# A change to a kernel

A Trainium2 kernel in raw Bass. Each change is traced through the code before it is run; then its result is given, and at the end why.

## The inputs

From the reference program:

~~~python
D_MODEL = 1024
BATCH = 1
SEQ = 512
DEPTH = 1
CHUNK = 64
POOL_WIDTH = D_MODEL // 2
POOL_GROUPS = 4
POOL_GROUP_DIM = POOL_WIDTH // POOL_GROUPS
POOL_WINDOWS = (2, 4, 8, 16)
CONV_WIDTH = D_MODEL // 2
CONV_K = 31
D_FF = 4 * D_MODEL
IN_COLS = POOL_WIDTH + 2 * CONV_WIDTH + 2 * D_MODEL
EPS = 1e-6
NSA_HEADS = 8
NSA_KV_GROUPS = 2
NSA_HPG = NSA_HEADS // NSA_KV_GROUPS
NSA_HEAD_DIM = 64
N_NSA_BRANCH = 3
CMP_LEN = 32
CMP_STRIDE = 16
CMP_HIDDEN = 128
SLC_LEN = 64
SLC_TOPK = 16
WINDOW = 512
Q_BLOCK = 128
FORCE_SCORE = 1.0e4
GLA_HEADS = 4
GLA_DK = 64
GLA_DV = 128
GLA_GATE_RANK = 16
GLA_GATE_TAU = 16.0
GLA_CHUNK = 64
ROPE_THETA = 500000.0
ROPE_DIM = NSA_HEAD_DIM // 4
D_FF_2 = (8 * D_MODEL + 3 * 256 - 1) // (3 * 256) * 256
NEG_INF = -1e30
NSA_Q_COLS = NSA_HEADS * NSA_HEAD_DIM
NSA_KV_COLS = N_NSA_BRANCH * 2 * NSA_KV_GROUPS * NSA_HEAD_DIM
NSA_GATE_COLS = NSA_HEADS * N_NSA_BRANCH
GLA_QK_COLS = GLA_HEADS * GLA_DK
GLA_V_COLS = GLA_HEADS * GLA_DV
def setup_inputs(seed=0):
    out = dict(first_inputs(seed))
    for name, value in second_inputs(seed + 1).items():
        if name != "x":
            out[name + "_2"] = value
    return out
def setup_inputs(seed=0):
    import zlib
    import numpy as np
    out = dict(_drawn_inputs(seed))
    spreads = {}
    factors = {'conv_b': 2.851,
     'conv_ln_b': 5.95,
     'norm_mix_2': 6.48,
     'cmp_pe_k_2': 8.0,
     'cmp_pe_v_2': 38.038,
     'cmp_k_w1_2': 3.97,
     'cmp_k_w2_2': 4.038,
     'gla_gate_b_2': 5.708,
     'gla_norm_2': 8.0,
     'norm_ffn_2': 17.057}
    for name, (base, spread) in spreads.items():
        noise = np.random.default_rng([zlib.crc32(name.encode()), seed]).standard_normal(out[name].shape)
        drawn = base * np.exp(spread * noise) if base else spread * noise
        out[name] = jnp.asarray(drawn.astype(out[name].dtype))
    for name, factor in factors.items():
        out[name] = (out[name] * factor).astype(out[name].dtype)
    return out
~~~

## The kernel

This version passes the check below. Parts that the changes do not touch are left out, as marked.

~~~python
import numpy as np
import concourse.bass as bass
from concourse import mybir
from contextlib import ExitStack
P = 128
T = 512
D = 1024
KT = D // P
TT = T // P
POOL_G = 4
CONV_K = 31
CONV_C = 512
CC = CONV_C // P
EPS = 1e-6
SLAB = 256
HEADS, HD = 8, 64
# ... lines 17 to 33 left out
class Count:
    def __init__(self, sem):
        self.sem, self.n, self.extra = sem, 0, 0
    def inc(self, ins):
        self.n += 1
        ins.then_inc(self.sem, 1)
    def wait(self, eng, back=0):
        eng.wait_ge(self.sem, self.n - back + self.extra)
# ... lines 42 to 78 left out
def build(nc, a, out):
    f32, f32r, bf16 = mybir.dt.float32, mybir.dt.float32r, mybir.dt.bfloat16
    ALU, ACT, AX = mybir.AluOpType, mybir.ActivationFunctionType, mybir.AxisListType
    ADD, SUB, MUL, MAX = ALU.add, ALU.subtract, ALU.mult, ALU.max
    def at(name, shape, dt, kb):
        return nc.alloc_sbuf_tensor_at(name, [P] + shape, dt, offset=16512 + int(kb * KB))
    def f(ap):
        return ap.bitcast(f32)
# ... lines 87 to 92 left out
    CB = 96
    IDENT = at("ident", [P], f32, CB)
# ... lines 95 to 106 left out
    SB = 105
# ... lines 108 to 111 left out
    R1 = 119.5
# ... lines 113 to 140 left out
    G = [nc.alloc_psum_tensor(f"gemm{i}", [P, T], f32) for i in range(4)]
    M = [nc.alloc_psum_tensor(f"misc{i}", [P, T], f32) for i in range(4)]
    ctx = ExitStack()
    sems = {}
    def S(name):
        if name not in sems:
            sems[name] = ctx.enter_context(nc.semaphore(name))
        return sems[name]
    raw_ready = [S(f"raw_ready{i}") for i in range(RING)]
    evac = [S(f"evacuated{i}") for i in range(4)]
    PH, s_at, b_at = {}, 0, 0
    for name, n, bps in [("in", 14, 2), ("pool_out", 2, 4), ("conv_out", 2, 4), ("wo", 4, 2)] + \
            [("up0", 4, 2), ("up1", 4, 2), ("down0", 4, 2), ("up2", 4, 2), ("down1", 4, 2), ("up3", 4, 2),
             ("down2", 4, 2), ("down3", 4, 2)] + \
            [("small", 1, 1), ("gla", 6, 2), ("nsa", 5, 2), ("merge_b", 4, 2), ("merge_a", 4, 2), ("branch2", 4, 4), ("wout", 4, 2),
             ("fup0", 8, 2), ("fup1", 8, 2), ("fdown0", 4, 2), ("fup2", 6, 2), ("fdown1", 4, 2), ("fdown2", 4, 2)]:
        PH[name] = (s_at, n, b_at, bps)
        s_at, b_at = s_at + n, b_at + n * bps
    N_SLABS = s_at
    BLOCKS_BEFORE = []
# ... lines 161 to 167 stand in the diff
        return raw_ready[SLOT[s]], 16 * sum(PIECES[x] for x in range(s + 1) if x not in EARLY and SLOT[x] == SLOT[s])
    def wide(t):
        return t[:].rearrange("p k c -> p (k c)").rearrange("p (k c) -> p k c", c=2 * SLAB)
    def evac_at(m, i=0, per=0):
        return evac[m % 4], m // 4 + 2 + i * (per // 4)
    EARLY = {PH["up0"][0] + 1: 0, PH["up0"][0] + 2: 1, PH["small"][0]: 2}
    EARLY_RAW, EARLY_HI, EARLY_LO = UPRAW + [SMRAW], UPHI + [SMHI], UPLO + [SMLO]
    RING_SLABS = [s for s in range(N_SLABS) if s not in EARLY]
# ... lines 176 to 189 left out
    def tiles(ap):
        return ap.rearrange("(k p) c -> p k c", p=P)
# ... lines 192 to 196 left out
    ONEB, GTH, GATES = at("one", [1], f32, CB + 8), at("gate_tanh_small", [TT, 24], f32, CB + 8.125), at("gates", [TT, 24], f32, CB + 8.5)
# ... lines 198 to 214 left out
    KTOK = at("k_tokens", [TT, GLA_H * GLA_DK], f32, SB + 4)
    VS = [at(f"v_stage{i}", [T], f32, SB + 10 + 2 * i) for i in range(2)]
    QR, QT = at("q_raw", [4, T], f32, R1 + 66), at("q_rope", [4, T], f32, R1 + 32)
    KR, VT = at("k_rope", [2, T], f32, R1 + 74), at("v_tokens", [2, TT, P], f32, R1 + 78)
    RAWC = at("kv_cmp_raw", [2, T], f32, R1 + 82)
# ... lines 220 to 241 stand in the diff
    ROOT_TOK, RSTD_TOK = at("out_root", [TT], f32, SB + 12), at("out_rstd", [TT], f32, SB + 12.5)
    OUT_BANKS = M[0:3] + [G[(PH["fdown2"][2] + k) % 4] for k in (7, 4, 5, 6)] + M[0:1]
    read = [S(f"misc_read{i}") for i in range(4)]
    STEPS = 8 * TT
    SCORE = [M[0:2], G[2:4]]
    GATE_FIRST, GATE_LAST = 12, 16
    GATE_DONE = [GATE_FIRST + (8 * 24 - GATE_FIRST - GATE_LAST) * n // (2 * STEPS) for n in range(2 * STEPS + 1)]
    BLOCK_STEP = [next((n // 2 for n in range(2 * STEPS) if GATE_DONE[n + 1] >= 24 * (bl + 1)), STEPS) for bl in range(8)]
# ... lines 250 to 253 left out
    def _(sp):
        for t in range(TT):
            sp.dma_start(XTOK[:, t, :], a["x"][0, t * P:(t + 1) * P, :]).then_inc(S(f"x_loaded{t}"), 16)
        def load(s, pieces):
            assert len(pieces) == PIECES[s]
            if s in EARLY:
                if s == PH["small"][0]:
                    sp.wait_ge(S("fhi_ready"), 4 * KT)
                else:
                    sp.wait_ge(S("block_full"), PH["wo"][2])
                for dst, src in pieces:
                    sp.dma_start(dst, src).then_inc(S(f"up_raw_ready{EARLY[s]}"), 16)
                return
            if s in PREV:
                sp.wait_ge(S("lo_done"), PREV[s] + 1)
            for dst, src in pieces:
                sp.dma_start(dst, src).then_inc(raw_ready[SLOT[s]], 16)
        def halves(s, w, k0, c0, kts=KT):
            h, raw = kts // 2, raw_of(s)
# ... lines 273 to 278 left out
        for c in range(CC):
            raw = raw_of(c)
# ... lines 281 to 296 left out
        w_2 = tiles(a["w_in_2"][0])
        s0 = PH["small"][0]
        raw = raw_of(s0)
        load(s0, [(raw[:, :, 0:32], w_2[:, :, C2_LR:C2_LR + 32]),
                  (raw[:, :, 32:P], w_2[:, :, C2_GATE:C2_GATE + 96])])
        for j, c0 in enumerate((C2_QG, C2_KG, C2_VG, C2_VG + SLAB, C2_RG, C2_RG + SLAB,
                                C2_KV, C2_KV + SLAB, C2_KV + 2 * SLAB)):
            load(s0 + 1 + j, halves(s0 + 1 + j, w_2, 0, c0))
        for j in range(2):
            raw = raw_of(s0 + 10 + j)
            load(s0 + 10 + j, [(raw[:, :, :].rearrange("p k (b g d) -> p k b g d", b=2, g=2)[:, :, b, g, :],
                                w_2[:, :, g * 4 * HD + (2 * j + b) * HD:g * 4 * HD + (2 * j + b + 1) * HD])
                               for b in range(2) for g in range(2)])
        s0 = PH["merge_b"][0]
# ... lines 311 to 322 stand in the diff
            s0, n = PH[name][0:2]
            for i in range(n // 2):
                for j, w in enumerate((w_g, w_u)):
                    load(s0 + j + 2 * i, halves(s0 + j + 2 * i, w, 0, c0 + SLAB * i))
        gate_up("fup0", 0)
# ... lines 328 to 341 left out
    def _(pe):
        def gemm(s, m, kts, col0, hi, lo, ready=None):
            pe.wait_ge(evac[m % 4], m // 4 + 1)
            bank, first = G[m % 4], True
# ... lines 346 to 353 left out
        def slab(s, hi, lo, kts=range(KT), ready=None):
            pe.wait_ge(S("lo_done"), s + 1)
# ... lines 356 to 361 left out
        def first_slab(s, blocks, hi_base, lo_base):
# ... lines 363 to 366 left out
            for w in (hi_of, lo_of):
                if w is lo_of:
                    pe.wait_ge(S("lo_done"), s + 1)
# ... lines 370 to 398 left out
        nc.tensor.transpose(M[1][:, 0:N_ROWS], ROWS_T[0:N_ROWS, :], IDENT[0:N_ROWS, 0:N_ROWS]).then_inc(S("rows_transposed"), 1)
        nc.tensor.transpose(M[2][:, 0:CONV_K * CC], CROWS_T[0:CONV_K * CC, :], IDENT[0:CONV_K * CC, 0:CONV_K * CC]).then_inc(S("rows_transposed"), 1)
# ... lines 401 to 420 left out
        pe.wait_ge(S("lo_done"), s + 1)
# ... lines 422 to 428 left out
        def half_depth(name, j, hi, lo, first=0, count=4):
            s0, _, b0, _ = PH[name]
            pe.wait_ge(S("lo_done"), s0 + j + 1)
# ... lines 432 to 500 left out
        misc = [Count(x) for x in read]
        def take(b):
            if misc[b].n or misc[b].extra:
                misc[b].wait(pe)
            misc[b].n += 1
            return M[b]
        hlo = H2
        s0, _, m0, _ = PH["small"]
# ... lines 509 to 571 left out
        def half(j, b):
            s = s0 + j
            m = BLOCKS_BEFORE[s] + b
            if b == 0:
                pe.wait_ge(S("lo_done"), s + 1)
# ... lines 577 to 595 left out
        misc[0].wait(pe)
        misc[1].wait(pe)
        for j in range(2):
            bank = take(2 + j)
# ... lines 600 to 606 left out
        misc[2].wait(pe)
        misc[3].wait(pe)
# ... lines 609 to 623 left out
        for hd in range(GLA_H):
            pe.wait_ge(S("gla_sq_ready"), hd + 1)
            bank = take(0) if hd == 0 else bank
            nc.tensor.matmul(bank[32 * hd:32 * hd + 32, :], INV[128][:, 0:32], SQH[hd], start=True, stop=True).then_inc(S("gla_mean"), 1)
        gate_block(2)
        pe.wait_ge(S("gla_rstd"), 1)
        for hd in range(GLA_H):
# ... lines 631 to 634 left out
        for n in range(6):
# ... lines 636 to 638 left out
            nc.tensor.matmul(take(n % 4)[:], ROT[:], x, start=True, stop=True).then_inc(S("rotated"), 1)
# ... lines 640 to 644 left out
        for kv in range(2):
            bank = take(2 + kv)
# ... lines 647 to 652 left out
        bank = take(0)
        for g in range(2):
            mm = nc.tensor.matmul(bank[64 * g:64 * g + 64, 0:N_CMP], W2[0][:], HX[0][:, 32 * g:32 * g + N_CMP], start=True, stop=True)
        mm.then_inc(S("kc_full"), 1)
        pe.wait_ge(S("hidden_ready"), 2)
        bank = take(1)
        for g in range(2):
            mm = nc.tensor.matmul(bank[0:32, 64 * g:64 * g + 64], HX[1][:, 32 * g:32 * g + 32], W2[1][:], start=True, stop=True)
        mm.then_inc(S("vc_full"), 1)
        misc[0].wait(pe)
        pe.wait_ge(S("masks_ready"), 1)
        banks = take(2), take(3)
        for g in range(2):
            nc.tensor.matmul(banks[g][:].rearrange("p (t h n) -> p t h n", h=4, n=32), IDENTB[:],
                             CMPMB[:].unsqueeze(2).broadcast_to([P, TT, 4, 32]), start=True, stop=False)
        for t in range(TT):
            for q in range(4):
                o = P * t + 32 * q
                for g in range(2):
                    mm = nc.tensor.matmul(banks[g][:, o:o + N_CMP], QR[64 * g:64 * g + 64, q, t * P:(t + 1) * P],
                                          KC[64 * g:64 * g + 64, 0:N_CMP], start=False, stop=t == TT - 1 and q == 3)
# ... lines 674 to 693 stand in the diff
                bl, kt, n = x // 24, x % 24 // 3, x % 3
                m, s = mM + bl, sM + bl // 2
                if x % 48 == 0:
                    pe.wait_ge(S("lo_done"), s + 1)
                if x % 24 == 0:
                    if bl < 2:
                        for b in range(mM - 4, mM):
                            if b % 4 == bl:
                                pe.wait_ge(*evac_at(b))
                    else:
                        pe.wait_ge(*evac_at(m - 2))
                w, y = ((hi_of, HHI), (hi_of, HLO), (lo_of, HHI))[n]
                mm = nc.tensor.matmul(G[bl % 2][:], w(s)[:, kt, P * (bl % 2):P * (bl % 2) + P], y[:, kt, :],
                                      start=x % 24 == 0, stop=x % 24 == 23)
# ... lines 708 to 714 stand in the diff
            for g in range(2):
                nc.tensor.matmul(banks[g][:, w:w + P], IDENTB[:], CAUSB[:], start=True, stop=False)
            if t:
                for g in range(2):
                    rows = slice(64 * g, 64 * g + 64)
                    nc.tensor.matmul(banks[g][:, 0:w], QT[rows, q, w:w + P], KR[rows, i, 0:w], start=False, stop=False)
            for g in range(2):
                rows = slice(64 * g, 64 * g + 64)
# ... lines 723 to 740 stand in the diff
        misc[1].wait(pe)
        scores(0)
        for b in range(mM - 4, mM):
            if b % 4 >= 2:
                pe.wait_ge(*evac_at(b))
        scores(1)
# ... lines 747 to 774 stand in the diff
            pe.wait_ge(S("lo_done"), s0 + j + 1)
            for b in range(4):
                hi, lo = ((OAHI, OALO), (OBHI, OBLO))[b % 2]
                gemm(s0 + j, b0 + 4 * j + b, range(4 * (b % 2), 4 * (b % 2) + 4), P * (b // 2), h(hi), h(lo))
        run("wout", h(HHI), h(HLO), ready=h_ready(H2 + KT))
        fbase = H2 + 2 * KT
        s0, _, b0, _ = PH["fup0"]
        pe.wait_ge(S("lo_done"), s0 + 1)
# ... lines 783 to 817 left out
    def _(act):
# ... lines 819 to 828 left out
        def split_hi(s):
            if s < N_SLABS:
# ... lines 831 to 833 left out
                nc.scalar.activation(part(hi_of(s), s), part(raw_of(s), s), ACT.Copy).then_inc(S("hi_done"), 1)
        def full(m, i=0, per=0):
            act.wait_ge(S("block_full"), m + 1 + i * per)
        def h_hi(base):
            for k in range(KT):
                act.wait_ge(S("hs_ready"), base + k + 1)
                nc.scalar.activation(HHI[:, k, :], HN[:, k, :], ACT.Copy).then_inc(S("hhi_ready"), 1)
# ... lines 841 to 855 left out
        for t in range(TT):
# ... lines 857 to 859 left out
            nc.scalar.activation(XSQ[:], XTOK[:, t, :], ACT.Square, accum_out=SUM4[:, t:t + 1]).then_inc(S("x_squared"), 1)
        act.wait_ge(S("x_squared"), TT)
        root.inc(nc.scalar.activation(ROOT4[:], SUM4[:], ACT.Sqrt, scale=1.0 / D, bias=EPSB[:]))
        for k in range(4):
            act.wait_ge(S("x_transposed"), k + 1)
            nc.scalar.activation(XT[:, k, :], G[k][:], ACT.Copy).then_inc(evac[k], 1)
        split_hi(0)
        h_hi(0)
        def merge_gate(j, m, i):
            full(m, i, 4)
            nc.scalar.activation(GT[:, j + (m - j - 12) + 4 * i, :], G[m % 4][:], ACT.Tanh, scale=0.5).then_inc(evac[m % 4], 1)
        for c in range(CC):
# ... lines 872 to 876 left out
            nc.scalar.activation(SG[c % 2][:], G[m % 4][:], ACT.Tanh, scale=0.5).then_inc(evac[m % 4], 1)
# ... lines 878 to 926 left out
        s0, _, b0, _ = PH["wo"]
# ... lines 928 to 995 left out
        s0, _, m0, _ = PH["small"]
        A_, same = nc.scalar.activation, Count(S("scalar_step"))
# ... lines 998 to 1009 left out
        for j in range(2):
            same.wait(act, 1)
            same.inc(A_(SQ[j][:], SQ[j][:], ACT.Exp, scale=-1.0))
        for j in range(2):
            same.wait(act, 1 - j)
            A_(HS[j][:], SQ[j][:], ACT.Ln, bias=ONEB[:]).then_inc(S("softplus_ready"), 1)
# ... lines 1016 to 1018 left out
        for hd in range(2):
            copy_out(m0 + 5 + hd, VS[hd][:])
        split(5)
        def v_out(hd):
            act.wait_ge(S("v_T"), hd + 1)
            A_(VG[:, :, hd, :], M[hd][:].rearrange("p (c d) -> p c d", d=P), ACT.Copy).then_inc(read[hd], 1)
        for hd in range(2):
            v_out(hd)
        for hd in range(2):
            copy_out(m0 + 7 + hd, VS[hd][:])
        split(6)
        def r_out(hd):
            full(m0 + 9 + hd)
            A_(RG[:, hd, :], G[(m0 + 9 + hd) % 4][:], ACT.Tanh, scale=0.5).then_inc(S("r_tanh"), 1)
        def level(l):
            for j in range(2):
                act.wait_ge(S("dd_ready"), 2 * l + j + 1)
                same.inc(A_(HS[j][:], HS[j][:], ACT.Abs))
                same.wait(act)
# ... lines 1038 to 1040 left out
                A_(SQ[j][:], HS[j][:], ACT.Exp, scale=-1.0 / 16).then_inc(S("decay_ready"), 1)
# ... lines 1042 to 1053 left out
        for k in range(7):
# ... lines 1055 to 1057 left out
            for i in range(2):
                if k == 4 + 2 * i:
                    act.wait_ge(S("vb_T"), i + 1)
                    A_(VT[:, i, :, :], M[0][:].rearrange("p (c d) -> p c d", d=P), ACT.Copy).then_inc(read[0], 1)
            if k < LEVELS - 2:
                level(k + 2)
            elif k == LEVELS - 2:
                for j in range(2):
                    act.wait_ge(S("dd_ready"), 2 * LEVELS + j + 1)
                    same.inc(A_(HS[j][:], HS[j][:], ACT.Abs))
                    same.wait(act)
                    act.wait_ge(S("ql_ready"), 2 * LEVELS - 1 + j)
                    act.wait_ge(S("kl_ready"), 2 * LEVELS - 1 + j)
                    A_(SQ[j][:], HS[j][:], ACT.Exp, scale=-1.0 / 16).then_inc(S("decay_ready"), 1)
        for j in range(2):
            act.wait_ge(S("kl_ready"), 2 * LEVELS + 1 + j)
            A_(SQ[j][:], CUM[:, j, :], ACT.Exp, scale=1.0 / 16).then_inc(S("q_decay"), 1)
            A_(EL[:, j, :], CUM[:, j, P - 1:T:P], ACT.Exp, scale=1.0 / 16).then_inc(S("chunk_decay"), 1)
# ... lines 1076 to 1082 left out
        for j in range(2):
            act.wait_ge(S("k_T"), j + 1)
            A_(KTOK[:, :, j * P:(j + 1) * P], M[j][:].rearrange("p (c d) -> p c d", d=P), ACT.Copy).then_inc(read[j], 1)
# ... lines 1086 to 1089 left out
        for hd in range(GLA_H):
            A_(OSB[:, hd, :], M[hd][:], ACT.Copy).then_inc(read[hd], 1)
        for hd in range(GLA_H):
            act.wait_ge(read[hd], (13, 12, 12, 12)[hd])
            A_(SQH[hd], OSB[:, hd, :], ACT.Square).then_inc(S("gla_sq_ready"), 1)
        act.wait_ge(S("gla_mean"), GLA_H)
        A_(RS4[:], M[0][:], ACT.Sqrt, bias=EPSB[:]).then_inc(read[0], 1)
        split(14)
        A_(TMP16[:, 0:1], EPSB[:], ACT.Tanh)
        for hd in range(GLA_H):
            act.wait_ge(S("ob_ready"), hd + 1)
            A_(OBHI[:, hd, :], OSB[:, hd, :], ACT.Copy, scale=0.5).then_inc(S("ob_hi_ready"), 1)
        for x in range(4):
            gate_out(x)
        for n in range(4):
            kv, g = n // 2, n % 2
            A_(Z[64:128, n, 0:T - 1], RAWC[64 * g:64 * g + 64, kv, 1:T], ACT.Copy).then_inc(S("windows_b"), 1)
        split(15)
        act.wait_ge(S("ob_lo_ready"), 4)
        for kv in range(2):
            act.wait_ge(read[2 + kv], 15)
            A_(HT[kv][:], HX[kv][:], ACT.Tanh, scale=0.5).then_inc(S("hidden_tanh"), 1)
        gate_out(4)
        gate_out(5)
        split(16)
        for g in range(2):
            act.wait_ge(read[2 + g], 16)
            x = PC[:, :, 4 * g:4 * g + 4, :]
# ... lines 1118 to 1152 stand in the diff
                split_hi(s0 + k // 2 + 1)
            act.wait_ge(S("merged_ready"), KT + k + 1)
            A_(HHI[:, k, :], HS[k % 2][:], ACT.Copy, scale=0.5).then_inc(S("hhi_ready"), 1)
        def x_square(base):
            def evacuate(j, m, i):
                act.wait_ge(*evac_at(m, i, 4))
                act.wait_ge(S("sq_added"), base + max(j, 1) + 4 * i)
                A_(SQ[j % 2][:], XT[:, j + 4 * i, :], ACT.Square).then_inc(S("ysq_ready"), 1)
            return evacuate
        s0, _, b0, _ = PH["wout"]
        last = x_square(2 * KT)
        for k in range(KT):
            if k % 2 == 0:
                split_hi(s0 + k // 2 + 1)
            if k == KT - 1:
                A_(TMP16[:, 0:1], EPSB[:], ACT.Sqrt)
                split_hi(s0 + 5)
            act.wait_ge(*evac_at(b0 + k))
            A_(NHI[:, k, :], XT[:, k, :], ACT.Copy, scale=col("norm_ffn_2", k)).then_inc(S("ffn_in_hi"), 1)
# ... lines 1172 to 1174 left out
        A_(RSTD[:], M[1][:], ACT.Copy).then_inc(S("mlp_rstd"), 1)
        def gate_up(name, ch):
            s0, n, b0, _ = PH[name]
            for i in range(n // 2):
                for j in range(2):
                    if s0 + j + 2 * i > PH["fup0"][0]:
                        split_hi(s0 + j + 1 + 2 * i)
                    for b in range(2):
                        m = b0 + 2 * j + b
                        act.wait_ge(*evac_at(m, i, 4))
                        if j == 0:
                            A_(SQ[b][:], HS[b][:], ACT.Tanh, scale=0.5).then_inc(S("ffn_tanh"), 1)
                        else:
                            A_(EHI[ch % 2][:, b + 2 * i, :], FG[b][:], ACT.Copy, scale=0.5).then_inc(S("fhi_ready"), 1)
# ... lines 1189 to 1193 left out
        s0, _, b0, _ = PH["fdown2"]
        last = x_square(3 * KT)
        for k in range(KT):
# ... lines 1197 to 1201 left out
            if k < KT - 1:
                A_(XG[:, k, :], XT[:, k, :], ACT.Copy, scale=col("norm_final_2", k)).then_inc(S("x_gained"), 1)
        act.wait_ge(S("mean_ready"), 7)
        A_(ROOT_TOK[:], M[3][:, 0:TT], ACT.Sqrt, bias=EPSB[:]).then_inc(S("out_rooted"), 1)
# ... lines 1206 to 1212 left out
    def _(dve):
        V = nc.vector
# ... lines 1215 to 1221 left out
        step = Count(S("vector_step"))
        def split_lo(s):
            if s < N_SLABS:
                dve.wait_ge(S("hi_done"), s + 1)
                V.tensor_tensor(part(lo_of(s), s), part(raw_of(s), s), f(part(hi_of(s), s)), SUB).then_inc(S("lo_done"), 1)
        def full(m, i=0, per=0):
            dve.wait_ge(S("block_full"), m + 1 + i * per)
        def residual(gain, factor):
            for k in range(KT):
                V.scalar_tensor_tensor(Y[:, k, :], Y[:, k, :], col(gain, k), factor[:], MUL, MUL).then_inc(S("y_scaled"), 1)
                if k:
                    dve.wait_ge(S("y_scaled"), scaled[0] + k)
                    V.tensor_tensor(XT[:, k - 1, :], XT[:, k - 1, :], Y[:, k - 1, :], ADD).then_inc(S("x_ready"), 1)
            dve.wait_ge(S("y_scaled"), scaled[0] + KT)
            V.tensor_tensor(XT[:, KT - 1, :], XT[:, KT - 1, :], Y[:, KT - 1, :], ADD).then_inc(S("x_ready"), 1)
# ... lines 1237 to 1258 left out
        step.wait(dve)
# ... lines 1260 to 1281 left out
        def weave(n, *channels):
            while n and any(taps_done[c] < CONV_K for c in channels):
                for c in channels:
# ... lines 1285 to 1291 left out
                    else:
                        dve.wait_ge(S("vector_step"), tap_at[c])
                        ins = V.scalar_tensor_tensor(y, x, w, y, MUL, ADD)
# ... lines 1295 to 1463 left out
        s0, _, m0, _ = PH["small"]
        split_lo(s0 + 2)
        dve.wait_ge(S("mlp_rstd"), 2)
        def scaled_out(m, dst, by=1.0):
# ... lines 1468 to 1480 left out
        def chunks(ap, n=P):
            return ap.rearrange("p (c n) -> p c n", n=n)
# ... lines 1483 to 1517 left out
        def pick(l):
            for hd in range(GLA_H):
                dve.wait_ge(S("level_full"), 4 * l + hd + 1)
                V.copy_predicated(chunks(A[:, hd, :]), LEVM[:, l:l + 1, :].broadcast_to([P, TT, P]), chunks(M[hd][:])).then_inc(read[hd], 1)
# ... lines 1522 to 1545 left out
        for j in range(2):
# ... lines 1547 to 1549 left out
            step.wait(dve)
            step.inc(V.scalar_tensor_tensor(ST[:, j, 1, :], ST[:, j, 0, :], EL[:, j, 1:2], u[:, P:2 * P], MUL, ADD))
            step.wait(dve)
            V.scalar_tensor_tensor(ST[:, j, 2, :], ST[:, j, 1, :], EL[:, j, 2:3], u[:, 2 * P:3 * P], MUL, ADD).then_inc(read[2 + j], 1)
        split(13)
        step.inc(V.memset(ONE32[:], 1.0 / 32))
        dve.wait_ge(read[0], 14)
        step.wait(dve)
        V.reciprocal(RS4[:], RS4[:]).then_inc(S("gla_rstd"), 1)
        split(14)
        for hd in range(GLA_H):
            b = (hd + 1) % 4
            dve.wait_ge(S("gla_rstd_full"), hd + 1)
            V.scalar_tensor_tensor(OSB[:, hd, :], OSB[:, hd, :], col("gla_norm_2"), M[b][:], MUL, MUL).then_inc(read[b], 1)
            dve.wait_ge(read[b], (15, 13, 13, 13)[b])
            V.tensor_tensor(OSB[:, hd, :], OSB[:, hd, :], RG[:, hd, :], MUL).then_inc(S("ob_ready"), 1)
        dve.wait_ge(S("rope_loaded"), 32)
        for n in range(6):
            if n == 4:
                for hd in range(GLA_H):
                    dve.wait_ge(S("ob_hi_ready"), hd + 1)
                    V.scalar_tensor_tensor(OBLO[:, hd, :], OSB[:, hd, :], 0.5, f(OBHI[:, hd, :]), MUL, SUB).then_inc(S("ob_lo_ready"), 1)
# ... lines 1572 to 1575 left out
            V.tensor_tensor(SQ[n % 2][:], M[n % 4][:], SIN[:], MUL).then_inc(read[n % 4], 1)
            dve.wait_ge(S("cos_ready"), n + 1)
            dve.wait_ge(read[n % 4], (16, 14, 14, 14, 17, 15)[n])
            V.tensor_tensor(dst, SQ[n % 2][:], HS[n % 2][:], ADD).then_inc(S("ropes_ready"), 1)
# ... lines 1580 to 1585 left out
        for kv in range(2):
# ... lines 1587 to 1589 left out
            step.wait(dve)
            V.tensor_scalar(chunks(HX[kv][:], 32)[:, :, 0:N_CMP], chunks(u[:, 0:66], 33)[:, :, 0:N_CMP],
                            HB[:, kv:kv + 1], None, ADD).then_inc(read[2 + kv], 1)
        for kv in range(2):
            dve.wait_ge(S("hidden_tanh"), kv + 1)
            V.scalar_tensor_tensor(HX[kv][:], HT[kv][:], 1.0, HX[kv][:], ADD, MUL).then_inc(S("hidden_ready"), 1)
        dve.wait_ge(S("kc_full"), 1)
        V.tensor_scalar(KC[:, 0:N_CMP], M[0][:, 0:N_CMP], 0.5, None, MUL).then_inc(read[0], 1)
        dve.wait_ge(S("vc_full"), 1)
        dve.wait_ge(S("blocks_zero"), 1)
        for g in range(2):
            for q in range(4):
                ins = V.tensor_scalar(VBD[32 * q:32 * q + 32, g, HD * q:HD * q + HD], M[1][0:32, HD * g:HD * g + HD], 0.5, None, MUL)
        ins.then_inc(read[1], 1)
        for g in range(2):
# ... lines 1605 to 1607 left out
            step.inc(V.reduce_max(mx, x, AX.X))
            step.wait(dve)
            step.inc(V.tensor_scalar(mx, mx, -1e29, None, MAX))
            step.wait(dve)
            V.tensor_tensor(PC[:, :, 4 * g:4 * g + 4, :], x, mx.unsqueeze(3).broadcast_to([P, TT, 4, 32]), SUB).then_inc(read[2 + g], 1)
        for g in range(2):
            sm = SMC[:, 16 * g:16 * g + 16].rearrange("p (t h) -> p t h", h=4)
            dve.wait_ge(S("cmp_probs"), g + 1)
            step.inc(V.reduce_sum(sm, PC[:, :, 4 * g:4 * g + 4, :], AX.X))
            step.wait(dve)
            step.inc(V.tensor_scalar(sm, sm, 1e-30, None, MAX))
            step.wait(dve)
            step.inc(V.reciprocal(sm, sm))
# ... lines 1621 to 1665 stand in the diff
            x = XT[:, j + 4 * i, :]
            V.tensor_tensor(x, x, G[m % 4][:], ADD).then_inc(evac[m % 4], 1)
        def ffn_in_lo(k):
            dve.wait_ge(S("ffn_in_hi"), k + 1)
            V.scalar_tensor_tensor(NLO[:, k, :], XT[:, k, :], col("norm_ffn_2", k), f(NHI[:, k, :]), MUL, SUB).then_inc(S("ffn_in_lo"), 1)
        s0, _, b0, _ = PH["wout"]
# ... lines 1672 to 1684 left out
        def gate_up(name, ch):
            s0, n, b0, _ = PH[name]
            for i in range(n // 2):
                for j in range(2):
                    if s0 + j + 2 * i > PH["fup0"][0]:
                        split_lo(s0 + j + 1 + 2 * i)
                    for b in range(2):
                        m = b0 + 2 * j + b
                        full(m, i, 4)
                        if j == 0:
# ... lines 1695 to 1697 left out
                            fstep.wait(dve)
                            fstep.inc(V.tensor_tensor(HS[b][:], HS[b][:], RSTD[:], MUL))
                        else:
                            k = KT * ch + b
                            fstep.wait(dve)
# ... lines 1703 to 1705 left out
                            V.scalar_tensor_tensor(ELO[ch % 2][:, b + 2 * i, :], FG[b][:], 0.5,
                                                   f(EHI[ch % 2][:, b + 2 * i, :]), MUL, SUB).then_inc(S("hlo_ready"), 1)
# ... lines 1708 to 1712 left out
        s0, _, b0, _ = PH["fdown2"]
# ... lines 1714 to 1722 left out
        V.reciprocal(RSTD_TOK[:], ROOT_TOK[:]).then_inc(S("out_inverted"), 1)
        dve.wait_ge(S("out_inverted"), 1)
        for k in DVE_TILES:
            dve.wait_ge(S("out_T"), k + 1)
            V.tensor_tensor(OTK[:, :, k * P:(k + 1) * P], OUT_BANKS[k][:].rearrange("p (t d) -> p t d", d=P),
                            RSTD_TOK[:].unsqueeze(2).broadcast_to([P, TT, P]), MUL).then_inc(S("out_ready"), 1)
    @block.gpsimd
    def _(pool):
        Q = nc.gpsimd
        Q.memset(VP[:, :, 0:30], 0.0).then_inc(S("pads_ready"), 1)
        gstep = Count(S("gpsimd_step"))
        def window_sum(g):
            pool.wait_ge(*evac_at(2 * CC + g))
            src = UP[g % 2]
            for l in range(g + 1):
                sh, lo = 1 << l, (2 << l) - 1
                dst = S2[l % 2]
                if l:
                    gstep.wait(pool)
                elif g:
                    pool.wait_ge(S("pooled_ready"), g)
                ins = Q.tensor_tensor(dst[:, lo:16 + T], src[:, lo:16 + T], src[:, lo - sh:16 + T - sh], ADD)
# ... lines 1745 to 1750 left out
        for i in range(2):
            Q.memset(UP[i][:, 0:16], 0.0).then_inc(S("pads_ready"), 1)
        for g in range(POOL_G):
            window_sum(g)
        def merge_sum(name, base, lo_base):
            s0, n, b0, bps = PH[name]
            for i in range(n // 2):
                for k in range(4):
# ... lines 1759 to 1762 left out
                    Q.tensor_tensor(HS[k % 2][:], GT[:, k + 4 * i, :], GT[:, KT + k + 4 * i, :], ADD).then_inc(S("merged_ready"), 1)
        for k in range(KT):
# ... lines 1765 to 1768 left out
            Q.tensor_tensor(HS[k % 2][:], GT[:, k, :], GT[:, KT + k, :], ADD).then_inc(S("merged_ready"), 1)
        def add_squares(n, mean_at, ready):
            pool.wait_ge(S("mean_ready"), mean_at)
            Q.memset(SQA[:], 0.0).then_inc(S("sq_added"), 1)
            for j in range(KT - 1):
                pool.wait_ge(*ready(j))
                pool.wait_ge(S("sq_added"), KT * n + 1 + j)
                Q.tensor_tensor(SQA[:], SQA[:], SQ[j % 2][:], ADD).then_inc(S("sq_added"), 1)
# ... lines 1777 to 1784 left out
        Q.tensor_copy(LEVM[:], LEV32[:]).then_inc(S("masks_small"), 1)
        Q.memset(ONEB[:], 1.0).then_inc(S("ones_ready"), 1)
        pool.wait_ge(S("block_full"), BLOCKS_BEFORE[PH["small"][0] + 3])
        Q.memset(A[:], 0.0).then_inc(S("attn_zero"), 1)
        pool.wait_ge(S("mean_ready"), 5)
        pool.dma_start(COS[:], a["c_cos"]).then_inc(S("rope_loaded"), 16)
        def decayed_k(l, at_):
            for j in range(2):
# ... lines 1793 to 1795 left out
                Q.tensor_tensor(KLS[l % 2][:, j, :], KG[:, j, :], SQ[j][:], MUL).then_inc(S("kl_ready"), 1)
# ... lines 1797 to 1805 left out
        for n in range(6):
# ... lines 1807 to 1810 left out
            Q.tensor_tensor(HS[n % 2][:], x, COS[:], MUL).then_inc(S("cos_ready"), 1)
        pool.wait_ge(S("ob_lo_ready"), GLA_H)
        for kv, name in enumerate(("cmp_pe_k_2", "cmp_pe_v_2")):
            Q.tensor_copy(Z[:, 2 * kv:2 * kv + 2, T:T + 32:2],
                          PV[:, ROW0[name]:ROW0[name] + 16].unsqueeze(1).broadcast_to([P, 2, 16])).then_inc(S("positions"), 1)
# ... lines 1816 to 1822 stand in the diff
            pool.wait_ge(S("lo_done"), s)
# ... lines 1824 to 1839 stand in the diff
    ctx.close()
_CONSTS = constants()
_OUT = (1, T, D)
def kernel(**inputs):
    import concourse.bacc as _bacc
# ... lines 1845 to 1857 left out
~~~

## The check

Each version is built for the chip and then run in the instruction-level simulator with its race detector on. The run must end, and the outputs must be finite and agree with the reference within bounds. A version can fail by a data race, a semaphore race, a deadlock, NaN or inf, wrong values, a read of memory that it has not written, or a refusal by the build. The simulator fills memory that was never written with NaN and refuses most reads of bytes that still belong to an earlier tile. The race detector takes semaphore waits and drains, with what follows from them, as order. Queue order serves between TensorE's matmuls and transposes, except in the row-tile case below; on another engine it does not order a compute instruction's write after an earlier compute instruction's read, whatever the distance. It also counts as data races, when nothing orders them, two engines on one PSUM bank and 32-partition quadrant, reads included; two matmuls from different row tiles of one tiling mode into one bank and quadrant; and two Pool instructions in which different Q7 cores both read or both write the same 16 partitions, the cores being counted from each operand's start partition. A wait on an engine's compute instruction covers its earlier compute instructions. Most reads of SBUF or PSUM bytes last written under another tensor's name are refused, padding included.

## Change 1, to the kernel above

~~~diff
--- before.py
+++ after.py
@@ -161,7 +161,8 @@
     for s0, n, b0, bps in PH.values():
         BLOCKS_BEFORE += [b0 + j * bps for j in range(n)]
     BLOCKS_BEFORE.append(b_at)
-    PIECES = [4 if PH["nsa"][0] + 3 <= s < PH["nsa"][0] + 5 else 2 for s in range(N_SLABS)]
+    PIECES = [4 if PH["nsa"][0] + 3 <= s < PH["nsa"][0] + 5 else 3 if PH["branch2"][0] <= s < PH["branch2"][0] + 4 else 2
+              for s in range(N_SLABS)]
     def raw_full(s):
         if s in EARLY:
             return S(f"up_raw_ready{EARLY[s]}"), 32
@@ -220,22 +221,20 @@
     COS, SIN = at("cos", [T], f32, SB + 8), at("sin", [T], f32, R1 + 86)
     OBHI, OBLO = at("ob_hi", [4, T], f32r, R1 + 40), at("ob_lo", [4, T], f32r, R1 + 48)
     Z = at("cmp_windows", [4, T + 32], f32, R1 + 56)
-    OA = at("oa_tokens", [TT, HEADS * HD], f32, R1 + 56)
     VBD = at("v_cmp_blocks", [2, 4 * HD], f32, R1 + 82)
     W2 = [at(f"cmp_w2_{i}", [HD], f32, CB + 6 + 0.25 * i) for i in range(2)]
     HX = [at(f"cmp_hidden{i}", [2 * 32], f32, R1 + 64.5 + 0.25 * i) for i in range(2)]
     HT = [at(f"cmp_tanh{i}", [2 * 32], f32, R1 + 65 + 0.25 * i) for i in range(2)]
     HB = at("cmp_bias", [2], f32, R1 + 65.5)
     KC = at("k_cmp", [32], f32, R1 + 65.625)
-    PC, PCT = at("p_cmp", [TT, HEADS, 32], f32, SB), at("p_cmp_T", [2 * TT, P], f32, SB + 4)
+    PC, PCT = at("p_cmp", [TT, HEADS, 32], f32, SB), [at(f"p_cmp_T{p}", [TT, P], f32, (R1 + 84, SB + 12)[p]) for p in range(2)]
     PB = [at(f"probs{i}", [2, T], f32, SB + 4 * i) for i in range(2)]
     PT = [at(f"probs_T{i}", [T], f32, SB + 8 + 2 * i) for i in range(2)]
-    OTMP = at("o_scaled", [T], f32, SB + 12)
     MXC, SMC, FC = (at(n, [TT * HEADS], f32, R1 + 86 + 0.125 * j) for j, n in enumerate(("cmp_max", "cmp_sum", "cmp_factor")))
     NG = [at(f"neg_max{i}", [2], f32, R1 + 86.625 + 0.0625 * i) for i in range(2)]
-    SUM = [at(f"row_sum{i}", [HEADS], f32, R1 + 86.75 + 0.0625 * i) for i in range(2)]
-    FS = at("o_factor", [HEADS], f32, R1 + 86.875)
-    OAHI, OALO = at("oa_hi", [4, T], f32r, R1 + 66), at("oa_lo", [4, T], f32r, R1 + 32)
+    SUM = [at(f"row_sum{i}", [2], f32, R1 + 86.75 + 0.0625 * i) for i in range(2)]
+    FS = [at(f"o_factor{i}", [2], f32, R1 + 86.5 + 0.0625 * i) for i in range(2)]
+    OAHI, OALO = at("oa_hi", [4, T], f32r, R1 + 66), at("oa_lo", [4, T], f32r, R1 + 56)
     FG = [at(f"ffn_now{i}", [T], f32, R1 + 82 + 2 * i) for i in range(2)]
     OTK = at("out_tokens", [TT, D], f32, R1)
     XG = at("x_gained", [KT, T], f32, R1 + 16)
@@ -311,12 +310,12 @@
         for j, q in enumerate((2, 3, 0, 1)):
             load(s0 + j, halves(s0 + j, w_2, 0, C2_MG + D + SLAB * q))
         run("merge_a", w_2, c0=C2_MG)
-        w_ua, w_ub = tiles(a["w_up_nsa_2"][0]), tiles(a["w_up_gla_2"][0])
+        w_ua, w_ub = a["w_up_nsa_2"][0].rearrange("(g q d) c -> g d q c", g=2, d=HD), tiles(a["w_up_gla_2"][0])
         s0 = PH["branch2"][0]
         for j in range(4):
             raw = raw_of(s0 + j)
-            load(s0 + j, [(raw[:, 0:4, :], w_ua[:, :, SLAB * j:SLAB * (j + 1)]),
-                          (raw[:, 4:8, :], w_ub[:, :, SLAB * j:SLAB * (j + 1)])])
+            load(s0 + j, [(raw[HD * g:HD * g + HD, 0:4, :], w_ua[g][:, :, SLAB * j:SLAB * (j + 1)]) for g in range(2)] +
+                         [(raw[:, 4:8, :], w_ub[:, :, SLAB * j:SLAB * (j + 1)])])
         run("wout", tiles(a["w_out_2"][0]))
         w_g, w_u, w_d = (tiles(a[n][0]) for n in ("w_ffn_gate_2", "w_ffn_up_2", "w_ffn_down_2"))
         def gate_up(name, c0):
@@ -674,20 +673,13 @@
                     if t == TT - 1 and q == 3:
                         mm.then_inc(S("cmp_scores"), 1)
         gate_block(7)
-        pe.wait_ge(S("cmp_probs"), 2)
+        pe.wait_ge(S("cmp_scaled"), 2)
         for t in range(TT):
             bank = take(t // 2) if t % 2 == 0 else bank
             for g in range(2):
                 mm = nc.tensor.transpose(bank[:, (2 * (t % 2) + g) * P:(2 * (t % 2) + g + 1) * P],
                                          PC[:].rearrange("p t h n -> p t (h n)")[:, t, P * g:P * (g + 1)], IDENT[:])
             mm.then_inc(S("probs_T_full"), 1)
-        for t in range(TT):
-            if t % 2 == 0:
-                misc[t // 2].wait(pe)
-            bank = take((2 + t) % 4)
-            for g in range(2):
-                mm = nc.tensor.matmul(bank[:, 256 * g:256 * g + 256], PCT[:, 2 * t + g, :], VBD[:, g, :], start=True, stop=True)
-            mm.then_inc(S("cmp_out_full"), 1)
         sM, _, mM, _ = PH["merge_a"]
         def gate_matmuls(first, last):
             for x in range(first, last):
@@ -708,7 +700,7 @@
                 if x % 24 == 23:
                     mm.then_inc(S("block_full"), 1)
         def scores(step):
-            i, t, q = step // 16, step % 16 // 4, step % 4
+            t, i, q = step // 8, step % 8 // 4, step % 4
             banks, w = SCORE[step % 2], t * P
             if step >= 2:
                 pe.wait_ge(S("exp_done"), 2 * step - 2)
@@ -723,18 +715,28 @@
                 nc.tensor.matmul(banks[g][:, w:w + P], QT[rows, q, w:w + P], KR[rows, i, w:w + P],
                                  start=False, stop=True).then_inc(S("scores_full"), 1)
         def transpose_probs(step, g):
-            t, q = step % 16 // 4, step % 4
-            pe.wait_ge(S("exp_done"), 2 * step + g + 1)
+            t, q = step // 8, step % 4
+            pe.wait_ge(S("probs_scaled"), 2 * step + g + 1)
             bank = take(2)
             for kb in range(t + 1):
                 mm = nc.tensor.transpose(bank[:, kb * P:(kb + 1) * P], PB[q % 2][:, g, kb * P:(kb + 1) * P], IDENT[:])
             mm.then_inc(S("probs_T_full"), 1)
-        def values(step, g):
-            i, t, q = step // 16, step % 16 // 4, step % 4
-            hd = 4 * g + q
+        def cmp_values(t):
+            if t:
+                pe.wait_ge(S("oa_lo_ready"), t)
+            else:
+                take(3)
+            for q in range(4):
+                for g in range(2):
+                    nc.tensor.matmul(M[3][HD * g:HD * g + HD, q * P:(q + 1) * P], VBD[:, g, HD * q:HD * q + HD],
+                                     PCT[t // 2][:, 2 * (t % 2) + g, :], start=q == 0, stop=False)
+        def values(step):
+            t, i, q = step // 8, step % 8 // 4, step % 4
+            misc[2].wait(pe)
             for kb in range(t + 1):
-                mm = nc.tensor.matmul(M[3][:, hd * HD:(hd + 1) * HD], PT[g][:, kb * P:(kb + 1) * P],
-                                      VT[:, i, kb, g * 64:g * 64 + 64], start=kb == 0, stop=kb == t)
+                for g in range(2):
+                    mm = nc.tensor.matmul(M[3][HD * g:HD * g + HD, q * P:(q + 1) * P], VT[:, i, kb, g * HD:g * HD + HD],
+                                          PT[g][:, kb * P:(kb + 1) * P], start=False, stop=step % 8 == 7 and kb == t)
             mm.then_inc(S("pv_done"), 1)
         pe.wait_ge(S("ropes_ready"), 6)
         misc[0].wait(pe)
@@ -747,28 +749,17 @@
         gate_matmuls(0, GATE_DONE[0])
         for step in range(STEPS):
             transpose_probs(step, 0)
-            if step:
-                values(step - 1, 1)
+            if step + 2 < STEPS:
+                scores(step + 2)
             gate_matmuls(GATE_DONE[2 * step], GATE_DONE[2 * step + 1])
             transpose_probs(step, 1)
-            if step + 2 < STEPS:
-                scores(step + 2)
             gate_matmuls(GATE_DONE[2 * step + 1], GATE_DONE[2 * step + 2])
-            if step % 4 == 0:
-                take(3)
-            values(step, 0)
-        misc[2].wait(pe)
-        values(STEPS - 1, 1)
+            if step % 8 == 0:
+                cmp_values(step // 8)
+            values(step)
         gate_matmuls(GATE_DONE[2 * STEPS], 8 * 24)
-        pe.wait_ge(S("oa_added"), 2 * TT + 1)
-        for k in range(4):
-            bank = take(k)
-            for t in range(TT):
-                mm = nc.tensor.transpose(bank[:, t * P:(t + 1) * P], OA[:, t, k * P:(k + 1) * P], IDENT[:])
-            mm.then_inc(S("oa_T"), 1)
+        pe.wait_ge(S("oa_lo_ready"), TT)
         s0, _, b0, _ = PH["branch2"]
-        for k in range(4):
-            misc[k].wait(pe)
         for bl in (6, 7):
             pe.wait_ge(*evac_at(mM + bl))
         for j in range(4):
@@ -1118,35 +1109,52 @@
             A_(x, x, ACT.Exp).then_inc(S("cmp_probs"), 1)
         for p in range(2):
             act.wait_ge(S("probs_T_full"), 2 * (p + 1))
-            A_(PCT[:, 4 * p:4 * p + 4, :], M[p][:].rearrange("p (c d) -> p c d", d=P), ACT.Copy).then_inc(read[p], 1)
+            A_(PCT[p][:], M[p][:].rearrange("p (c d) -> p c d", d=P), ACT.Copy).then_inc(read[p], 1)
         gate_out(6)
         gate_out(7)
         sM, _, mM, _ = PH["merge_a"]
         def a_out(bl):
             full(mM + bl)
             A_(GT[:, bl, :], G[bl % 2][:], ACT.Tanh, scale=0.5).then_inc(evac[(mM + bl) % 4], 1)
-        for step in range(STEPS):
-            t, q = step % 16 // 4, step % 4
+        def probs(step):
+            t, q = step // 8, step % 4
             w = (t + 1) * P
             for g in range(2):
                 act.wait_ge(S("neg_ready"), 2 * step + g + 1)
                 if step >= 2:
                     act.wait_ge(S("probs_T_full"), 2 * step + 1 + g)
                 A_(PB[q % 2][:, g, 0:w], SCORE[step % 2][g][:, 0:w], ACT.Exp, bias=NG[q % 2][:, g:g + 1],
-                   accum_out=SUM[t % 2][:, 4 * g + q:4 * g + q + 1]).then_inc(S("exp_done"), 1)
-            if step == 1:
+                   accum_out=SUM[q % 2][:, g:g + 1]).then_inc(S("exp_done"), 1)
+        def scale_probs(step):
+            t, q = step // 8, step % 4
+            act.wait_ge(S("factor_ready"), step + 1)
+            for g in range(2):
+                x = PB[q % 2][:, g, 0:(t + 1) * P]
+                A_(x, x, ACT.Copy, scale=FS[q % 2][:, g:g + 1]).then_inc(S("probs_scaled"), 1)
+        def oa_hi(t):
+            act.wait_ge(S("pv_done"), 8 * t + 8)
+            A_(OAHI[:, :, t * P:(t + 1) * P], M[3][:].rearrange("p (q n) -> p q n", n=P), ACT.Copy).then_inc(S("oa_hi_ready"), 1)
+        probs(0)
+        probs(1)
+        scale_probs(0)
+        for step in range(STEPS):
+            if step + 1 < STEPS:
+                scale_probs(step + 1)
+            if step and step % 8 == 0:
+                oa_hi(step // 8 - 1)
+            if step + 2 < STEPS:
+                probs(step + 2)
+            if step == 0:
                 split_hi(sM + 1)
             for bl in range(8):
                 if step == BLOCK_STEP[bl] + 1:
                     a_out(bl)
                     if bl % 2:
                         split_hi(sM + bl // 2 + 2)
+        oa_hi(TT - 1)
         for bl in range(8):
             if BLOCK_STEP[bl] + 1 >= STEPS:
                 a_out(bl)
-        for k in range(4):
-            act.wait_ge(S("oa_T"), k + 1)
-            A_(OAHI[:, k, :], M[k][:], ACT.Copy).then_inc(S("oa_hi_ready"), 1)
         s0 = PH["branch2"][0]
         for k in range(KT):
             if k % 2 == 0:
@@ -1621,45 +1629,44 @@
             step.wait(dve)
             step.inc(V.tensor_tensor(FC[:].rearrange("p (t h) -> p t h", h=HEADS)[:, :, 4 * g:4 * g + 4], sm,
                                      GATES[:, :, 12 * g:12 * g + 12:3], MUL))
+        for g in range(2):
+            x = PC[:, :, 4 * g:4 * g + 4, :]
+            step.wait(dve, 1 - g)
+            V.tensor_tensor(x, x, FC[:].rearrange("p (t h) -> p t h", h=HEADS)[:, :, 4 * g:4 * g + 4].unsqueeze(3).broadcast_to([P, TT, 4, 32]),
+                            MUL).then_inc(S("cmp_scaled"), 1)
         split(16)
-        step.wait(dve)
-        for t in range(TT):
-            dve.wait_ge(S("cmp_out_full"), t + 1)
-            b = (2 + t) % 4
-            V.tensor_tensor(chunks(OA[:, t, :], HD), chunks(M[b][:], HD),
-                            FC[:, 8 * t:8 * t + 8].unsqueeze(2).broadcast_to([P, HEADS, HD]), MUL).then_inc(read[b], 1)
         def row_max(s):
-            w = (s % 16 // 4 + 1) * P
+            w = (s // 8 + 1) * P
             for g in range(2):
                 dve.wait_ge(S("scores_full"), 2 * s + g + 1)
                 V.reduce_max(NG[s % 2][:, g:g + 1], SCORE[s % 2][g][:, 0:w], AX.X, negate=True).then_inc(S("neg_ready"), 1)
         def probs_copy(s, g):
-            w = (s % 16 // 4 + 1) * P
+            w = (s // 8 + 1) * P
             dve.wait_ge(S("probs_T_full"), 4 + 2 * s + g + 1)
             V.tensor_copy(PT[g][:, 0:w], M[2][:, 0:w]).then_inc(read[2], 1)
-        def scaled_values(n):
-            i, t = n // TT, n % TT
-            dve.wait_ge(S("pv_done"), 8 * (n + 1))
-            step.inc(V.reciprocal(FS[:], SUM[t % 2][:]))
+        def factor(s):
+            t, i, q = s // 8, s % 8 // 4, s % 4
+            dve.wait_ge(S("exp_done"), 2 * s + 2)
+            step.inc(V.reciprocal(FS[q % 2][:], SUM[q % 2][:]))
             step.wait(dve)
-            step.inc(V.tensor_tensor(FS[:], FS[:], GATES[:, t, 1 + i:24:3], MUL))
-            step.wait(dve)
-            dve.wait_ge(S("oa_added"), n + 1)
-            V.tensor_tensor(chunks(OTMP[:], HD), chunks(M[3][:], HD),
-                            FS[:].unsqueeze(2).broadcast_to([P, HEADS, HD]), MUL).then_inc(read[3], 1)
+            V.tensor_tensor(FS[q % 2][:], FS[q % 2][:], GATES[:, t, 3 * q + 1 + i:24:12], MUL).then_inc(S("factor_ready"), 1)
+        def oa_lo(t):
+            dve.wait_ge(S("oa_hi_ready"), t + 1)
+            cols = slice(t * P, (t + 1) * P)
+            V.tensor_tensor(OALO[:, :, cols], M[3][:].rearrange("p (q n) -> p q n", n=P), f(OAHI[:, :, cols]), SUB).then_inc(S("oa_lo_ready"), 1)
         row_max(0)
         row_max(1)
+        factor(0)
         for s in range(STEPS):
             probs_copy(s, 0)
-            if s and s % 4 == 0:
-                scaled_values(s // 4 - 1)
-            probs_copy(s, 1)
+            if s + 1 < STEPS:
+                factor(s + 1)
             if s + 2 < STEPS:
                 row_max(s + 2)
-        scaled_values(STEPS // 4 - 1)
-        for k in range(4):
-            dve.wait_ge(S("oa_hi_ready"), k + 1)
-            V.tensor_tensor(OALO[:, k, :], M[k][:], f(OAHI[:, k, :]), SUB).then_inc(read[k], 1)
+            if s and s % 8 == 0:
+                oa_lo(s // 8 - 1)
+            probs_copy(s, 1)
+        oa_lo(TT - 1)
         merge("branch2", 4 * KT, 0.5)
         def add_to_x(j, m, i):
             full(m, i, 4)
@@ -1816,7 +1823,6 @@
         pool.wait_ge(S("windows_a"), 4)
         pool.wait_ge(S("windows_b"), 4)
         Q.memset(VBD[:], 0.0).then_inc(S("blocks_zero"), 1)
-        Q.memset(OTMP[:], 0.0).then_inc(S("oa_added"), 1)
         sM = PH["merge_a"][0]
         def merge_split_lo(s):
             pool.wait_ge(S("hi_done"), s + 1)
@@ -1824,16 +1830,8 @@
             for k in range(0, KT, 2):
                 ins = Q.tensor_tensor(lo_of(s)[:, k:k + 2, :], raw_of(s)[:, k:k + 2, :], f(hi_of(s)[:, k:k + 2, :]), SUB)
             ins.then_inc(S("lo_done"), 1)
-        merge_split_lo(sM + 1)
-        for step in range(STEPS):
-            for bl in (1, 3, 5):
-                if step == BLOCK_STEP[bl] + 1:
-                    merge_split_lo(sM + bl // 2 + 2)
-            if step % 4 == 3:
-                n = step // 4
-                t = n % TT
-                pool.wait_ge(read[3], 17 + n + 1)
-                Q.tensor_tensor(OA[:, t, :], OA[:, t, :], OTMP[:], ADD).then_inc(S("oa_added"), 1)
+        for j in range(1, 5):
+            merge_split_lo(sM + j)
         merge_sum("branch2", KT, H2 + KT)
         add_squares(2, 5, lambda j: (S("ysq_ready"), KT + j + 1))
         add_squares(3, 6, lambda j: (S("ysq_ready"), 2 * KT + j + 1))
~~~

### Trace

1. Hunks in order.
 - `PIECES`: 3 for the four `branch2` slabs.
 - Layout: `OA`, `OTMP` go. `PCT` splits into two 2 KiB tensors at R1+84 and SB+12. `SUM` shrinks to [2], `FS` doubles, `OALO` moves to R1+56.
 - Sync queue: `w_ua` is loaded in two 64-partition pieces.
 - PE: waits `cmp_scaled`; `cmp_out` matmuls leave. `scores` takes order (t, i, q). `transpose_probs` waits `probs_scaled`. `cmp_values` and `values` accumulate into `M[3]`. The `oa_T` transposes leave.
 - ScalarE: `probs`, `scale_probs`, `oa_hi`; `split_hi(sM + 1)` at step 0.
 - VectorE: PC scaling, `factor`, `oa_lo`; `scaled_values` leaves.
 - Pool: the `OTMP` memset and the `oa_added` adds leave; `merge_split_lo(sM + j)` runs for j = 1..4.

2. Pieces. Each branch2 load has 2 + 1 = 3 entries, so the assert holds, and `raw_full` sums the same list. `"(g q d) c -> g d q c"` sends row (4g+q)·64+d to partition 64g+d, chunk q. `M[3]` holds d at partitions 64g.. and q at columns 128q.., and `oa_hi` copies it to chunk q. The layouts agree.

3. Space. `PCT[0]` is R1+84..86, over the tail of `RAWC` (R1+82..86). Can windows still be reading `RAWC`? `blocks_zero` follows `windows_a` and `windows_b`. VectorE waits for it before `VBD`, then reaches `cmp_scaled`, then PE transposes, then ScalarE writes. Ordered. `PCT[1]` (SB+12..14) clears `PT[1]` (SB+10..12); `PB[1]` (SB+4..8) no longer meets `PCT`. `OALO` (R1+56..64) lies over `Z`, whose PE reads ended long before. `QT` at R1+32 is no longer overwritten while scores still read it. `FS` at 86.5 and 86.5625 stays clear of `FC` (86.25..86.375) and `NG` (86.625).

4. PC scaling. `step.wait(dve, 1 - g)`: FC for g=0 is four increments back, so n-1 covers it; g=1 waits n. Masked rows give 0 × a finite factor = 0. PE waits `cmp_scaled` 2. `factor` slices 3q+1+i and 3q+13+i, which are heads q and 4+q, two values, matching `FS`.

5. Accumulation in `M[3]`. For q=0, g=0 the start clears quadrants 0 and 1 over the bank; g=1 clears 2 and 3. Later q find clear bits and overwrite, and `values` then adds. The Trainium skill's PSUM page says exactly this of `first_mm` and the zero region. All these matmuls use 128 rows, so only column tiles differ and no row-tile conflict arises. `VBD` and `PCT` are ordered before PE by `take(1)`, `misc[0].wait` and `misc[1].wait`.

6. Step 0 trips. ScalarE: `probs(0)`, `probs(1)`, `scale_probs(0)` after `factor_ready` 1. PE `tp(0,0)` needs `probs_scaled` 1; `scores(2)` needs `exp_done` 2. VectorE `copy(0,0)`, `factor(1)` (`exp_done` 4, met), `row_max(2)`, `copy(0,1)`. ScalarE `probs(2)` needs `neg_ready` 5 and `probs_T_full` 5, 6; both arrive. No cycle.
 Reuse: SUM, FS and NG of step s+2 follow `factor_ready`, `exp_done` and `scores_full`. PT[g] is rewritten after `tp(s,g)`, which PE issues after `values(s-1)`.

7. Step 8. PE `cmp_values(1)` waits `oa_lo_ready` 1; VectorE `oa_lo(0)` waits `oa_hi_ready` 1; ScalarE waits `pv_done` 8, from `values(7)`. `scale_probs(9)` needs `factor(9)`, which VectorE runs before `oa_lo`. It moves. Step 31 ends with `oa_hi(3)`, `oa_lo(3)`. `M[3]` is not touched by two engines at once.

8. Gate blocks. GATE_DONE grows 164 over 64 halves. Block 5 completes at half 51 (step 25), block 6 at step 30, block 7 after the loop. ScalarE therefore issues `split_hi(sM + 4)` after `a_out(5)` in iteration 26, and `split_hi(sM + 5)` first in the branch2 loop at k=0. No gate block waits on an evacuation that lies behind it.

9. `lo_done` is one counter raised by Pool for sM+1..sM+4 and by VectorE afterwards. Slab sM+4 is branch2's first. On the way in, `pool.wait_ge(S("lo_done"), s)` orders Pool after VectorE. What orders VectorE's increment for sM+5 after Pool's for sM+4?
 - Before: Pool ran `merge_split_lo(sM + 4)` at step 26, then raised `oa_added` to 8 at step 27, and VectorE's `scaled_values(7)` waited `oa_added` 8. That closed it.
 - After: `oa_added` is gone. Apart from its own `vector_step`, the new VectorE loop waits only on `probs_T_full`, `exp_done`, `scores_full` and `oa_hi_ready`, all from PE and ScalarE.
 - Does PE wait for Pool's sM+4? `gate_matmuls` waits `lo_done` up to sM+4, that is slabs through sM+3. Slab sM+4 is awaited only at branch2, `pe.wait_ge(S("lo_done"), s0 + j + 1)`.
 - `split_lo(sM+5)` itself waits only `hi_done`.

10. Consequence. If VectorE's split of sM+5 comes before its first wait on a branch2 block, `lo_done` ≥ sM+5 at PE can be met by that increment while Pool's split of sM+4 is unfinished. The body of `merge` is left out, as are the waits in `split_hi`. The printed siblings (`gate_up` on VectorE, the branch2 loop on ScalarE) split the next slab before waiting on blocks, and double-buffered halves need only sM+3 finished. If `merge` waited `full` first, PE's wait would close it.

11. Other removals. `read[3]` is no longer raised after 16, while `take(3)` counts once more; no printed later line waits on it. `M[3]` and the score banks are settled by `oa_lo_ready` 4 before branch2.

12. Weighing. The arithmetic, layout and the softmax pipeline close. The open place is the handover of `lo_done` from Pool to VectorE, whose ordering edge went with `oa_added`. The forecast is a semaphore race there; a pass remains possible if the unseen lines order the two increments.

Verdict before the run: it fails with a semaphore race (chance of passing: 38 in 100).

### Result

The version failed with a semaphore race.

~~~text
SemaphoreRace: DVE (I-11353) increments semaphore 114:lo_done from 75 to 76 and is not ordered after SP (I-439)'s wait for it >= 75, which can be met by Pool (I-12057) (incremented it to 75) and also by this update: on hardware the wait may pass after either.
~~~

## Trying a fix

Step 9 found it. `sM` is 70, so slab sM+4 is 74: Pool raises `lo_done` to 75, VectorE's split of slab 75 raises it to 76. The exposed wait is SP's `PREV[s] + 1` = 75. VectorE must wait for Pool's 75 before `merge("branch2", ...)`.

~~~diff
--- before.py
+++ after.py
@@ -1668,4 +1668,5 @@
             probs_copy(s, 1)
         oa_lo(TT - 1)
+        dve.wait_ge(S("lo_done"), PH["branch2"][0] + 1)
         merge("branch2", 4 * KT, 0.5)
         def add_to_x(j, m, i):
~~~

The wait for 75 puts VectorE's increment to 76 after every increment that SP's wait counts, and PE's branch2 wait gains the same order. Pool's split of slab 74 needs `split_hi(sM + 4)` in ScalarE's iteration 26, which needs nothing from VectorE after `oa_lo(TT - 1)`, so no cycle appears. No count or space changes. The remaining risk is another ordering that went with `oa_added`, hidden in the left-out merge lines. Chance of passing: 83 in 100.

The patched version passed the check.

The run confirms that this one wait removes the reported race and that no second fault lay behind it in the simulator; the patched version was not run on a chip. The patch cures the fault, and every hunk of the change stays. It gives up only the possible overlap of VectorE's split of slab 75 with Pool's split of slab 74.

## Why change 1 failed

The rule: an increment that a wait for at least a count did not count, but that could also meet it in place of one it counted, is safe only when it is ordered after the wait, or after the increments that the wait counted. The message applies this rule.

Before the change, Pool split slab sM+4 at step 26 and raised `oa_added` to 8 at step 27, and VectorE's `scaled_values(7)` waited for 8.

A chip is exposed too: the Trainium skill's page "Trainium Kernel Development and Optimization" calls the engines unsynchronized. If Pool lagged (not run), SP could reload the raw buffer that Pool still reads, and PE's wait for the same value could pass before the low part of slab sM+4 is complete. How often that lag occurs is unknown.

The trace in hindsight. The forecast was right, and step 9 decided it: it names the handover of `lo_done` from Pool's slab sM+4 to VectorE's sM+5.

Step 9's "Slab sM+4 is awaited only at branch2" holds for PE, of which it speaks. Steps 9 and 10 leave out SP, which waits for the same value through `PREV[s] + 1`, and SP's wait is the one reported.

Step 10 rested on the left-out body of `merge` and on a guess from `gate_up`. The result settles that doubt: nothing there orders VectorE's increment after Pool's. The patched version's pass shows no second fault.

Step 3's "no longer" about `QT` is wrong for the old kernel, which wrote `OALO` only after `oa_T`, when every score had been computed. The new `oa_lo` writes inside the loop, while `scores` still reads `QT`, but each `oa_lo(t)` writes only the columns of block t, whose scores are done by then.

To carry over. When a change removes a semaphore between two engines that take turns raising one counter, list every engine that waits for the first engine's last value. Then check that the second engine's first increment is still ordered after the first engine's last increment, or else after each of those waits.
